# A change to a kernel

A Trainium2 kernel in raw Bass. Each change is traced through the code before it is run; then its result is given, and at the end why.

## The inputs

From the reference program:

~~~python
D_MODEL = 1024
BATCH = 1
SEQ = 2048
DEPTH = 1
PL_DIM = 256
MIX_WIDTH = D_MODEL
DIFF_WIDTH = MIX_WIDTH // 2
RWKV_WIDTH = MIX_WIDTH - DIFF_WIDTH
DIFF_HEAD_DIM = 64
DIFF_HEADS = DIFF_WIDTH // (2 * DIFF_HEAD_DIM)
RWKV_HEAD = 64
RWKV_HEADS = RWKV_WIDTH // RWKV_HEAD
D_DECAY_LORA = 64
D_AAA_LORA = 64
D_GATE_LORA = 160
IN_COLS = 3 * DIFF_WIDTH + 3 * RWKV_WIDTH
ROPE_THETA = 10000.0
Q_BLOCK = 128
NORM_EPS = 1e-6
SUBLN_EPS = 1e-5
GN_EPS = 64e-5
N_GROUPS = 4
EXPERTS_PER_GROUP = 8
N_EXPERTS = N_GROUPS * EXPERTS_PER_GROUP
TOP_K = 2
D_EXPERT = 512
MOE_BLOCK = 128
MAX_POS_OFFSET = 1024
kernel_name = "hymba_diffattn_rwkv7_hmoe_block"
~~~

The reference program's inputs, by name, type and shape:

~~~text
x: float32 [1, 2048, 1024]
p: float32 [1, 1, 2048, 256]
positions: int32 [1, 2048]
attn_norm_g: float32 [1, 1024]
w_in: float32 [1, 1024, 3072]
q_norm_g: float32 [1, 64]
k_norm_g: float32 [1, 64]
lambda_q1: float32 [1, 64]
lambda_k1: float32 [1, 64]
lambda_q2: float32 [1, 64]
lambda_k2: float32 [1, 64]
diff_out_g: float32 [1, 128]
mu_rkv: float32 [1, 3, 512]
mu_wag: float32 [1, 3, 1024]
w0: float32 [1, 512]
w_lora_a: float32 [1, 1024, 64]
w_lora_b: float32 [1, 64, 512]
a0: float32 [1, 512]
a_lora_a: float32 [1, 1024, 64]
a_lora_b: float32 [1, 64, 512]
g_lora_a: float32 [1, 1024, 160]
g_lora_b: float32 [1, 160, 512]
k_k: float32 [1, 512]
k_a: float32 [1, 512]
r_k: float32 [1, 8, 64]
gn_w: float32 [1, 512]
gn_b: float32 [1, 512]
w_out: float32 [1, 1024, 1024]
moe_norm_g: float32 [1, 1024]
w_group: float32 [1, 1024, 4]
w_expert_router: float32 [1, 4, 1024, 8]
w_gate: float32 [1, 32, 1024, 512]
w_up: float32 [1, 32, 1024, 512]
w_down: float32 [1, 32, 512, 1024]
w_pl: float32 [1, 256, 1024]
pl_norm_g: float32 [1, 1024]
pl_gate_norm_g: float32 [1, 1024]
w_pl_gate: float32 [1, 1024, 1024]
~~~

## The kernel

This version passes the check below. Parts that the changes do not touch are left out, as marked.

~~~python
import math
from contextlib import ExitStack, nullcontext
import numpy as np
import concourse.bass as bass
from concourse import mybir
F32 = mybir.dt.float32
I32 = mybir.dt.int32
BF16 = mybir.dt.bfloat16
U32 = mybir.dt.uint32
ALU = mybir.AluOpType
ACT = mybir.ActivationFunctionType
AX = mybir.AxisListType
P = 128
SEQ, D = 2048, 1024
# ... lines 15 to 17 left out
RW = 512
# ... lines 19 to 21 left out
DH = 64
# ... lines 23 to 25 left out
BANK = 512
# ... lines 27 to 33 left out
def phase_project(nc, t, ident):
# ... lines 35 to 47 left out
    Z = {key: n for n, key in enumerate(order)}
    NAMES = (("zr",), ("q", "k"), ("v",), ("zk", "zv"))
    BANKS = 4
    def by_scalar(key):
        return key[0] in ("g", "q") or (key[0] == "v" and key[1] % 2 == 0)
    ACT_EV = {key: n + 1 for n, key in enumerate(k for k in order if by_scalar(k))}
    DVE_EV = {key: n + 1 for n, key in enumerate(k for k in order if not by_scalar(k))}
# ... lines 55 to 59 left out
    with ExitStack() as ctx:
# ... lines 61 to 130 left out
        def _(sp):
# ... lines 132 to 148 left out
            def store(key):
                n, (name, i) = STAGED[key], key
                rows = slice(i * P, (i + 1) * P)
                if name == "v":
                    dst = t["v"][rows, :]
                elif name[0:2] in MIXED:
                    c = MIXED.index(name[0:2])
                    now = t["zn"] if name in MIXED else t["zr"][1:SEQ + 1, :]
                    dst = now[rows, c * BANK:(c + 1) * BANK]
                else:
                    dst = t["lo"][("w", "a", "g").index(name), rows, :]
# ... lines 160 to 259 left out
        def _(act):
# ... lines 261 to 266 left out
            def square(i):
                act.wait_ge(x_in[i % 2], 16 * (i // 2 + 1))
                nc.scalar.activation(junk[:], x_sb[i % 2][:], ACT.Square, accum_out=ss[:, i % 2:i % 2 + 1]).then_inc(ss_done, 1)
            def raw(i):
# ... lines 271 to 273 left out
                nc.scalar.copy(hT[s][:, 0:4, 0:1], hT[1 - s][:, 0:4, P:P + 1]).then_inc(hTa, 1)
            def high(i):
# ... lines 276 to 280 left out
                nc.scalar.copy(hs[i % 3][:, 0, :, :].bitcast(F32R), hT[i % 2][:, :, 1:P + 1]).then_inc(h_high, 1)
# ... lines 282 to 287 left out
            def evac(key):
                act.wait_ge(z_done, Z[key] + 1)
                wait_free_stage(act, key)
                n = STAGED[key]
                nc.scalar.copy(stage[n % Z_STAGES][:], pZ[:, Z[key] % BANKS, :]).then_inc(ev_act, 1)
                act.wait_ge(ev_act, ACT_EV[key])
                act.sem_inc(staged[n % Z_STAGES], 1)
            def lora_out(i):
                for name in ("w", "a"):
                    n = STAGED[(name, i)]
                    act.wait_ge(ev_dve, DVE_EV[(name, i)])
# ... lines 299 to 306 left out
            for i in range(TILES):
# ... lines 308 to 317 left out
                if i == 2:
# ... lines 319 to 322 left out
                    nc.scalar.activation(cos_t[:], turns, ACT.Sin, bias=half_pi[:], scale=-1.0).then_inc(s_trig, 1)
            lora_out(TILES - 1)
            def q_turned(i):
                act.wait_ge(qkT_psum, i + 1)
                act.wait_ge(qT_out, 16 * i)
                nc.scalar.copy(qkT[:, 0:4, :], pT[:, 0, :].rearrange("p (k n) -> p k n", k=4)).then_inc(qkTa, 1)
            for i in range(TILES):
# ... lines 330 to 333 left out
                nc.scalar.copy(qk[s][:, 0:BANK], pZ[:, Z[("q", i)] % BANKS, :]).then_inc(ev_act, 1)
                act.wait_ge(ev_act, ACT_EV[("q", i)])
                act.wait_ge(ev_dve, DVE_EV[("k", i)])
                act.wait_ge(qss_done, i)
                nc.scalar.activation(qsq[:].rearrange("p g d -> p (g d)"), qk[s], ACT.Square).then_inc(sq_done, 1)
# ... lines 339 to 350 left out
        def _(dve):
            def split(n):
# ... lines 353 to 355 left out
                nc.vector.tensor_tensor(part(1), landing(n), part(0), ALU.subtract).then_inc(w_low, 1)
# ... lines 357 to 366 left out
            def low(i):
                dve.wait_ge(h_high, i + 1)
                part = lambda k: hs[i % 3][:, k, :, :].bitcast(F32R)
                nc.vector.tensor_tensor(part(1), hT[i % 2][:, :, 1:P + 1], part(0), ALU.subtract).then_inc(h_low, 1)
            def evac(key):
                n = STAGED[key]
                dve.wait_ge(z_done, Z[key] + 1)
                wait_free_stage(dve, key)
                bank = pZ[:, Z[key] % BANKS, :]
                if key[0] in ("w", "a"):
                    nc.vector.tensor_tensor(stage[n % Z_STAGES][:], bank, bias[:, ("w", "a").index(key[0]), :], ALU.add).then_inc(ev_dve, 1)
                else:
                    nc.vector.tensor_copy(stage[n % Z_STAGES][:], bank).then_inc(ev_dve, 1)
                    dve.wait_ge(ev_dve, DVE_EV[key])
                    dve.sem_inc(staged[n % Z_STAGES], 1)
            def evac_mixed(name, i):
                now, past = STAGED[(name, i)], STAGED[(name + "_past", i)]
                bank = pZ[:, Z[(name, i)] % BANKS, :]
# ... lines 385 to 389 left out
                nc.vector.tensor_tensor(stage[now % Z_STAGES][:], bank, stage[past % Z_STAGES][:], ALU.subtract).then_inc(ev_dve, 1)
                dve.wait_ge(ev_dve, DVE_EV[(name, i)])
                dve.sem_inc(staged[past % Z_STAGES], 1)
                dve.sem_inc(staged[now % Z_STAGES], 1)
            def mix_lora():
# ... lines 395 to 400 left out
                nc.vector.tensor_tensor(wl[:, :, 0, :], wl[:, :, 0, :], wl[:, :, 1, :], ALU.subtract).then_inc(s_wl_rdy, 1)
# ... lines 402 to 463 left out
            def rotate(i):
                s, h = i % 2, DH // 2
                q3 = qn[s].rearrange("p (g d) -> p g d", d=DH)
                dve.wait_ge(ev_act, ACT_EV[("q", i)])
# ... lines 468 to 477 left out
                nc.vector.tensor_reduce(qss[:], qsq[:], AX.X, ALU.add).then_inc(qss_done, 1)
# ... lines 479 to 485 left out
                nc.vector.tensor_tensor(q3, q3, qrs[:].unsqueeze(2).broadcast_to([P, 16, DH]), ALU.mult).then_inc(rot_done, 1)
            for i in range(TILES):
                dve.wait_ge(z_done, Z[("k", i)] + 1)
                nc.vector.tensor_copy(qk[i % 2][:, BANK:D], pZ[:, Z[("k", i)] % BANKS, :]).then_inc(ev_dve, 1)
                dve.wait_ge(ev_dve, DVE_EV[("k", i)])
# ... lines 491 to 505 left out
        def _(pe):
# ... lines 507 to 513 left out
            def free_bank(key):
                n = Z[key] - BANKS
                if n >= 0:
                    if by_scalar(order[n]):
                        pe.wait_ge(ev_act, ACT_EV[order[n]])
                    else:
                        pe.wait_ge(ev_dve, DVE_EV[order[n]])
                return pZ[:, Z[key] % BANKS, :]
            def chunk(p, i, name, c):
                m = p * TILES + i
                bank = free_bank((name, i))
# ... lines 525 to 611 left out
def phase_attention(nc, t, ident, spent=()):
# ... lines 613 to 634 left out
    with ExitStack() as ctx:
        sb = lambda n, s, d=F32: ctx.enter_context(nc.sbuf_tensor(n, s, d))
        sem = lambda n: t["semctx"].enter_context(nc.semaphore(n))
# ... lines 638 to 715 left out
        def _(act):
            act.wait_ge(lam_s, 1)
            nc.scalar.activation(lexp[:], lsum[:], ACT.Exp).then_inc(lam_e, 1)
# ... lines 719 to 723 left out
            def rescale(g):
                c = CH[g] - 1
                for m in range(2):
                    nc.scalar.activation(fac[g % 2][:, 0:c, m], nmax[g % 2][:, 0:c, m], ACT.Exp,
                                         bias=nmax[g % 2][:, c, m:m + 1], scale=-1.0).then_inc(fac_done, 1)
# ... lines 729 to 734 left out
            def copy_aT(g, u):
# ... lines 736 to 739 left out
                nc.scalar.copy(aT[n % 2][:, 0:U[g][u]], pT[:, 0:U[g][u]]).then_inc(Tc_done, 1)
            def take_o(g):
# ... lines 742 to 744 left out
                nc.scalar.activation(o_n[g % 4][:], pO[:], ACT.Copy, scale=rden[g % 4][:, 0:1]).then_inc(on_done, 1)
# ... lines 746 to 762 left out
        def _(dve):
# ... lines 764 to 771 left out
            nc.vector.tensor_reduce(lsum[:], lprod[:], AX.X, ALU.add).then_inc(lam_s, 1)
# ... lines 773 to 777 left out
            def maxima(n):
# ... lines 779 to 781 left out
                if c == 0:
                    nc.vector.tensor_reduce(now, scores_of(n, W[g][c]), AX.X, ALU.max, negate=True).then_inc(max_done, 1)
# ... lines 784 to 899 left out
HV = 8
CK = 64
DECAY = math.exp(-0.5)
GN_EPS = 64e-5
LEVELS = (1, 2, 4, 8, 16, 32)
class Events:
    def __init__(self, sem, names):
        self.sem, self.at = sem, {n: k + 1 for k, n in enumerate(names)}
        assert len(self.at) == len(names)
        self.n, self.seen = len(names), 0
    def value(self, name, step):
        return self.nth(self.at[name], step)
    def nth(self, k, step):
        return step * self.n + (self.n + k)
    def in_order(self, name):
# ... lines 915 to 934 stand in the diff
def bank_of(name):
    return MAIN_JOBS.index(name) % BANKS if name in MAIN_JOBS else BANKS + PREP_JOBS.index(name) % 2
def before_in_bank(name):
    k = PE_JOBS.index(name)
    for back, names in ((0, PE_JOBS[:k]), (1, PE_JOBS[k:])):
        same = [other for other in names if bank_of(other) == bank_of(name)]
        if same:
            return same[-1], back
def phase_rwkv(nc, t, ident):
    with ExitStack() as ctx:
        sb = lambda n, s, d=F32: ctx.enter_context(nc.sbuf_tensor(n, s, d))
        sem = lambda n: t["semctx"].enter_context(nc.semaphore(n))
        two = lambda n, s, d=F32: [sb(f"{n}{k}", s, d) for k in range(2)]
        z = two("c_z", [P, 3 * RW]); rkv = two("c_rkv", [P, 3 * RW])
        sig = two("c_sig", [P, RW]); a = two("c_a", [P, RW]); g = two("c_g", [P, RW])
        k_k = sb("c_kk", [P, RW]); k_a = sb("c_ka", [P, RW]); r_k = sb("c_rk", [P, RW])
        gn_w = sb("c_gnw", [P, RW]); gn_b = sb("c_gnb", [P, RW])
        Pt = sb("c_P", [P, RW]); iP = sb("c_invP", [P, RW]); cumsb = sb("c_cum", [P, RW]); Pex = sb("c_Pex", [P, RW])
        kk0 = sb("c_kk0", [P, RW]); sq = sb("c_sq", [P, RW]); kp = sb("c_kp", [P, RW]); kkn = sb("c_kkn", [P, RW]); bb = sb("c_b", [P, RW])
        rk = sb("c_rkp", [P, RW]); bon = sb("c_bon", [P, HV]); ssk = sb("c_ssk", [P, HV]); rsk = sb("c_rsk", [P, HV])
        AD = two("c_AD", [P, 2, HV, DH])
        Bh = two("c_Bh", [P, RW]); Kh = two("c_Kh", [P, RW]); Rh = sb("c_Rh", [P, RW]); V = two("c_V", [P, RW]); bv = two("c_bv", [P, RW])
        cT = two("c_cT", [P, 4, 4, P])
        pc = two("c_pc", [P, 4, 2])
        AR1 = two("c_AR1", [P, HV, 2, CK]); AR2 = two("c_AR2", [P, HV, 2, CK])
        T = two("c_T", [P, HV, CK])
# ... lines 961 to 963 left out
        S = [two(f"c_S{k}", [P, 4, DH]) for k in range(2)]
# ... lines 965 to 970 left out
        cs_p = sem("C_masks"); passed = sem("C_passed")
        PE = Events(sem("C_pe"), PE_JOBS); AC = Events(sem("C_act"), ACT_EV)
        DV = Events(sem("C_dve"), DVE_EV); PO = Events(sem("C_pool"), POOL_EV)
        block = ctx.enter_context(nc.Block())
        def bank(name):
            return ps[:, bank_of(name), :]
# ... lines 977 to 991 left out
        def heads(ap):
            return ap.rearrange("p (h d) -> p h d", d=DH)
        @block.sync
        def _(sp):
            for dst, name in ((k_k, "k_k"), (k_a, "k_a"), (r_k, "r_k"), (gn_w, "gn_w"), (gn_b, "gn_b")):
                src = t[name].rearrange("h n -> (h n)") if name == "r_k" else t[name]
                sp.dma_start(dst[:], src.partition_broadcast(P)).then_inc(par, 16)
            def load(i, s):
                sp.dma_start(z[s][:], t["zn"][bass.ds(i * P, P), :]).then_inc(z_in[s], 16)
                sp.dma_start(rkv[s][:], t["zr"][bass.ds(i * P, P), :]).then_inc(z_in[s], 16)
                sp.dma_start(sig[s][:], t["lo"][0, bass.ds(i * P, P), :]).then_inc(z_in[s], 16)
# ... lines 1003 to 1005 left out
            sp.sem_inc(o_out, 16)
            sp.dma_start(g[0][:], t["lo"][2, 0:P, :]).then_inc(g_in[0], 16)
            sp.dma_start(g[1][:], t["lo"][2, P:2 * P, :]).then_inc(g_in[1], 16)
            def step(i, s, what, j):
                if "tail" in what:
                    sp.wait_ge(PO.sem, PO.value("out", i))
                    sp.dma_start(t["mix"][bass.ds((i - 1) * P, P), RW:2 * RW], yo[:]).then_inc(o_out, 16)
                    if "prep" in what:
                        sp.dma_start(g[1 - s][:], t["lo"][2, bass.ds((i + 1) * P, P), :]).then_inc(g_in[1 - s], 16)
            def reload(i, s):
                sp.wait_ge(PO.sem, PO.value("bv", i - 1))
                sp.wait_ge(DV.sem, DV.value("bon", i - 1))
                sp.wait_ge(AC.sem, AC.value("vcopy", i - 1))
# ... lines 1019 to 1032 left out
        def _(pool):
# ... lines 1034 to 1059 left out
            def step(i, s, what, j):
                n = 1 - s
                def ev(name, make):
                    if group(name) in what:
                        PO.in_order(name)
                        make().then_inc(PO.sem, 1)
                    else:
                        PO.in_order(name)
                        pool.drain().then_inc(PO.sem, 1)
                def mul(out, x0, x1, op=ALU.mult):
                    return lambda: pool.tensor_tensor(out, x0, x1, op)
                real = "prep" in what
                r_, k_, v_ = (slice(c * RW, (c + 1) * RW) for c in range(3))
                if real:
                    pool.wait_ge(z_in[n], nth(i + 1, j, 1) * 64 + 64)
                    pool.tensor_tensor(rkv[n][:, k_], rkv[n][:, k_], z[n][:, k_], ALU.add)
                    pool.drain()
# ... lines 1077 to 1107 stand in the diff
                    pool.drain()
                    pool.tensor_tensor(tiny[:], tiny[:], cst[:, 1, :], ALU.add)
                    pool.drain()
                ev("rsy", mul(rsy[:], tiny[:], cst[:, 2, :], ALU.pow))
                if "tail" in what:
                    pool.wait_ge(DV.sem, DV.value("yn", i))
                    pool.wait_ge(g_in[n], nth(i - 1, j, 0) * 16 + 16)
                    pool.wait_ge(o_out, i * 16)
                    pool.tensor_tensor(yo[:], y[:], gn_w[:], ALU.mult)
                    pool.drain()
# ... lines 1118 to 1121 left out
                if real:
                    pool.wait_ge(DV.sem, DV.value("bon", i))
                ev("bv", lambda: pool.tensor_tensor(heads(bv[n][:]), heads(rkv[n][:, 2 * RW:3 * RW]), bon[:].unsqueeze(2).broadcast_to([P, HV, DH]), ALU.mult))
# ... lines 1125 to 1127 left out
        def _(act):
            act.wait_ge(cs_p, 1)
            def step(i, s, what, j):
                n = 1 - s
                def ev(name, make, *waits):
                    if group(name) in what:
                        for e, other in waits:
                            act.wait_ge(e.sem, e.value(other, i))
                        AC.in_order(name)
                        make().then_inc(AC.sem, 1)
                    else:
                        AC.in_order(name)
                        act.drain().then_inc(AC.sem, 1)
                def evac(name, out, src=None, waits=()):
                    b = bank(name)
                    ev(name, lambda: nc.scalar.copy(out, src(b) if src else b), (PE, name), *waits)
                def four(b):
                    return b.rearrange("p (h n) -> p h n", h=4)
                def narrow(b):
                    return b[:, 0:4 * CK].rearrange("p (h n) -> p h n", h=4)
                def tr(level):
                    evac(f"Tr{level}", TP[:].rearrange("p j c n -> p (j c n)"))
                def w_(f):
# ... lines 1151 to 1193 stand in the diff
            dve.wait_ge(cs_p, 1)
            nc.vector.tensor_scalar(bits[:, 0, :], bits[:, 0, :], CK - 1, None, ALU.bitwise_and)
            dve.drain()
            nc.vector.tensor_tensor(bits[:, 2, :], bits[:, 0, :], bits[:, 1, :], ALU.bitwise_xor)
            dve.drain()
            for b in range(len(LEVELS)):
                nc.vector.tensor_scalar(lv[:, b, :], bits[:, 2, :], b, None, ALU.logical_shift_right)
                nc.vector.tensor_scalar(bits[:, 1, :], bits[:, 0, :], b, 1, ALU.logical_shift_right, ALU.bitwise_and)
                dve.drain()
                nc.vector.tensor_scalar(lv[:, b, :], lv[:, b, :], 1.0, None, ALU.is_equal)
# ... lines 1204 to 1207 left out
            def step(i, s, what, j):
                n = 1 - s
                started = not (isinstance(i, int) and i < 0)
                def ev(name, make, *waits):
                    if group(name) in what:
                        for e, other in waits:
                            dve.wait_ge(e.sem, e.value(other, i))
                        if name[:2] in ("G3", "TX"):
                            dve.sem_inc(passed, 1)
                        DV.in_order(name)
                        make().then_inc(DV.sem, 1)
                    else:
                        DV.in_order(name)
                        dve.drain().then_inc(DV.sem, 1)
                def fill_T(name, level, f):
                    def make():
                        src = bank(name)[:, 0:4 * CK].rearrange("p (h n) -> p h n", h=4)
                        m = lv[:, level, :].unsqueeze(1).broadcast_to([P, 4, CK])
                        return nc.vector.copy_predicated(T[s][:, half(f), :], m, src)
                    ev(name, make, (PE, name))
                def masked(name, dst, f):
                    ev(name, lambda: nc.vector.tensor_tensor(dst[s][:, half(f), :, :].rearrange("p h k n -> p h (k n)"),
                                                             bank(name).rearrange("p (h n) -> p h n", h=4),
                                                             maskC[:].rearrange("p k n -> p (k n)").unsqueeze(1).broadcast_to([P, 4, P]), ALU.mult),
# ... lines 1232 to 1241 stand in the diff
                    dve.wait_ge(PO.sem, PO.value("kk0", i))
                    dve.wait_ge(z_in[n], nth(i + 1, j, 1) * 64 + 64)
# ... lines 1244 to 1256 stand in the diff
                    def mn():
                        b = bank(f"MN{c}")
                        nc.vector.tensor_tensor(MT[:, c, :, :], b[:, 0:4 * DH].rearrange("p (a d) -> p a d", d=DH),
# ... lines 1260 to 1286 stand in the diff
                def mean():
                    nc.vector.tensor_reduce(s1[:], heads(y[:]), AX.X, ALU.add)
                    dve.drain()
                    return nc.vector.tensor_scalar(s1[:], s1[:], 1.0 / DH, None, ALU.mult)
# ... lines 1291 to 1302 stand in the diff
        def _(pe):
            pe.wait_ge(cs_p, 1)
            def step(i, s, what, j):
                n = 1 - s
                first = isinstance(i, int) and i < 0
                def ready(names, waits):
                    asked = list(waits)
                    for name in names:
                        last, back = before_in_bank(name)
# ... lines 1312 to 1318 left out
                    pe.sem_inc(passed, 1)
                def skipped(name):
# ... lines 1321 to 1323 left out
                    pe.drain().then_inc(PE.sem, 1)
                    return True
                def job(name, make, *waits):
                    if not skipped(name):
                        ready((name,), waits)
                        PE.in_order(name)
                        make(bank(name)).then_inc(PE.sem, 1)
                def two_jobs(names, make, *waits):
                    if skipped(names[0]):
                        skipped(names[1])
                        return
                    ready(names, waits)
                    for n_ in range(8):
                        for k, name in enumerate(names):
                            last = make(bank(name), k, n_)
                            if n_ == 7:
                                PE.in_order(name)
                                last.then_inc(PE.sem, 1)
                def each(name, hs, mm, *waits):
                    def make(b):
                        for h in hs:
                            last = mm(b, h)
                        return last
                    job(name, make, *waits)
                def chunked(name, hs, mm, *waits):
                    def make(b):
                        for h in hs:
                            for r in CHUNKS:
                                last = mm(b[r], h, r)
                        return last
                    job(name, make, *waits)
# ... lines 1355 to 1358 left out
                def cum(b):
                    return nc.tensor.matmul(b, maskG[:, 1, :], sig[n][:], start=True, stop=True)
                def chunk_ends(b):
# ... lines 1362 to 1372 left out
                def g12(name, kind):
                    def make(b, k, n_):
                        j, r, rows = n_ // 2, CHUNKS[n_ % 2], slice(DH * k, DH * k + DH)
                        return nc.tensor.matmul(b[r, j * P:(j + 1) * P], cT[s][rows, j, kind, r], cT[s][rows, j, 0:2, r], start=True, stop=True)
                    two_jobs((name + "a", name + "b"), make)
                def tr(level):
                    def make(b):
                        for p in range(4):
                            last = nc.tensor.transpose(b[:, p * P:(p + 1) * P], T[s][:, 2 * p:2 * p + 2, :].rearrange("p h n -> p (h n)"), ident[:])
                        return last
                    job(f"Tr{level}", make, (DV, "G3b" if level == 0 else f"TX{level}b", 0))
                def x_(level, f):
                    r = CHUNKS[AB.index(f)]
                    each(f"X{level}{f}", range(HV), lambda b, h: nc.tensor.matmul(cols(b[at(h)], h // 2, CK), AR1[s][r, h, 0, :], T[s][r, h, :], start=True, stop=True),
                         (DV, "G1b" if level == 1 else f"TX{level - 1}b", 0))
                def tx(level, f):
                    def make(b):
                        for h in hs_of(f):
                            for c, r in enumerate(CHUNKS):
                                last = nc.tensor.matmul(cols(b[r], h // 2, CK), TP[at(h), h // 2, c, :], X[at(h), c, h // 2, :], start=True, stop=True)
                        return last
                    job(f"TX{level}{f}", make, (AC, f"X{level}b", 0), (AC, f"Tr{level - 1}", 0))
                def w_(f):
                    chunked(f"W{f}", hs_of(f), lambda b, h, r: nc.tensor.matmul(cols(b, h // 2, P), TT[n][r, h, :], AD[n][r, :, h, :], start=True, stop=True),
                            (AC, "Tr5", 1))
                def mn(b, c, h):
                    r, o, col, hc = CHUNKS[c], at(h), (h // 2) * DH, slice(h * DH, h * DH + DH)
                    nc.tensor.matmul(b[o, col:col + DH], WU[r, h, 0, :], Bh[n][r, hc], start=True, stop=True)
                    nc.tensor.matmul(b[o, 4 * DH + col:4 * DH + col + DH], Bh[n][r, hc], WU[r, h, 1, :], start=True, stop=False)
                    return nc.tensor.matmul(b[o, 4 * DH + col:4 * DH + col + DH], Kh[n][r, hc], V[n][r, hc], start=False, stop=True)
                def rt(b, c, h):
                    r = CHUNKS[c]
                    return nc.tensor.matmul(b[at(h), (h // 2) * CK:(h // 2 + 1) * CK], WU[r, h, 0, :], AR1[n][r, h, 1, :], start=True, stop=True)
                def y0(b, h):
                    for r in CHUNKS:
                        nc.tensor.matmul(cols(b[r], h, DH), AR1[n][r, h, 1, :], WU[r, h, 1, :], start=True, stop=False)
                    for r in CHUNKS:
                        last = nc.tensor.matmul(cols(b[r], h, DH), AR2[n][r, h, 1, :], V[n][r, h * DH:(h + 1) * DH], start=False, stop=True)
                    return last
                def s_(c):
                    each(f"S{c}", range(HV), lambda b, h: nc.tensor.matmul(b[at(h), (h // 2) * DH:(h // 2 + 1) * DH], MT[at(h), c, h // 2, :], S[n][c][at(h), h // 2, :], start=True, stop=True),
                         (DV, f"MN{c}", 0), *(((DV, "S0", 0),) if c else ((DV, "S1", 1),)))
                def y_(b, k, n_):
                    j, c, rows = n_ // 2, n_ % 2, slice(DH * k, DH * k + DH)
                    return nc.tensor.matmul(cols(b[CHUNKS[c]], j, DH), RpT[rows, j, CHUNKS[c]], S[n][c][rows, j, :], start=True, stop=True)
                def d_(b, h, r):
                    return nc.tensor.matmul(cols(b, h, DH), AR2[s][r, h, 0, :], V[s][r, h * DH:(h + 1) * DH], start=True, stop=True)
                def t_(p):
                    def make(b):
# ... lines 1422 to 1428 stand in the diff
                def level(l):
# ... lines 1430 to 1441 stand in the diff
            for i in range(1, TILES - 1):
                step(i, i % 2, {"main", "tail", "prep"}, None)
            step(TILES - 1, 1, {"main", "tail"}, None)
            step(TILES, 0, {"tail"}, None)
def half(f):
    return slice(AB.index(f), HV, 2)
def hs_of(f):
    return range(AB.index(f), HV, 2)
GROUPS, PER_GROUP = 4, 8
# ... lines 1451 to 1475 left out
def load_matrix(sp, t, dst, name, e, landed):
    sp.dma_start(dst, t[name][bass.ds(e, 1)].rearrange("o (k p) n -> p (o k) n", p=P)).then_inc(landed, 16)
# ... lines 1478 to 1504 left out
def phase_out(nc, t, ident, logits):
    with ExitStack() as ctx:
        sb = lambda n, s, d=F32: ctx.enter_context(nc.sbuf_tensor(n, s, d))
        sem = lambda n: t["semctx"].enter_context(nc.semaphore(n))
# ... lines 1509 to 1521 left out
        passed = sem("D_passed")
        block = ctx.enter_context(nc.Block())
        @block.sync
        def _(sp):
# ... lines 1526 to 1542 left out
            def step(i, s):
# ... lines 1544 to 1547 left out
                sp.dma_start(t["y"][bass.ds(i * 2 * P + BLOCKS // 2 * P, 2 * P), :].rearrange("(b p) n -> p b n", p=P),
                             zeros[:].unsqueeze(1).broadcast_to([P, 2, D])).then_inc(z_out, 16)
# ... lines 1550 to 1562 left out
        def _(pool):
            pool.memset(zeros[:], 0.0).then_inc(zeroed, 1)
            rsqrt = Rsqrt(pool, sb, "d_rsqrt", sem("D_rsqrt"))
            def step(i, s):
                pool.wait_ge(ss_done, i + 1)
                pool.sem_inc(passed, 1)
# ... lines 1569 to 1571 left out
        def _(act):
# ... lines 1573 to 1575 left out
            def copy_hT(i):
                act.wait_ge(hT_psum, i + 1)
                nc.scalar.copy(h2T[:, 0:4, :], p_hT[:, 0, :].rearrange("p (k n) -> p k n", k=4)).then_inc(hT_a, 1)
# ... lines 1579 to 1583 left out
            def step(i, s):
# ... lines 1585 to 1592 left out
                nc.scalar.activation(h2[s][:], x1[s][:], ACT.Square, accum_out=ss[:, s:s + 1]).then_inc(ss_done, 1)
# ... lines 1594 to 1596 left out
        def _(dve):
# ... lines 1598 to 1604 left out
            def copy_logits(i):
                dve.wait_ge(lg_psum, i + 1)
                nc.vector.tensor_copy(logits[:, bass.ds(i, 1), :], p_l[:, 0:GROUPS + EXPERTS].unsqueeze(1)).then_inc(lg_sb, 1)
# ... lines 1608 to 1612 left out
            def step(i, s):
# ... lines 1614 to 1625 left out
                dve.sem_inc(x1_done, 1)
# ... lines 1627 to 1676 left out
def phase_route(nc, t, logits, wts, dest, ids, tab, ends, order, wgu, wd, gu_in, dn_in):
    with ExitStack() as ctx:
        sb = lambda n, s, d=F32: ctx.enter_context(nc.sbuf_tensor(n, s, d))
        sem = lambda n: t["semctx"].enter_context(nc.semaphore(n))
# ... lines 1681 to 1688 left out
        before = sb("r_before", [P, P]); ones = sb("r_ones", [P, P])
# ... lines 1690 to 1707 left out
        def _(sp):
            for landed in gu_in + dn_in:
                sp.sem_inc(landed, 16)
# ... lines 1711 to 1716 left out
        def _(pool):
# ... lines 1718 to 1726 left out
            pool.sem_inc(s_c, 1)
        @block.scalar
        def _(act):
            act.wait_ge(s_gm, 1)
            nc.scalar.activation(gex[:], gex[:], ACT.Exp).then_inc(s_ge, 1)
            act.wait_ge(s_d, 1)
            nc.scalar.activation(diff[:], diff[:], ACT.Exp).then_inc(s_de, 1)
# ... lines 1734 to 1746 left out
        def _(dve):
# ... lines 1748 to 1762 left out
            tt(gex[:], logits[:, :, 0:GROUPS], gmax[:, :, 0:1].broadcast_to(s4), ALU.subtract).then_inc(s_gm, 1)
# ... lines 1764 to 1783 left out
            tt(diff[:].unsqueeze(2), emax[:, :, 1:2], emax[:, :, 0:1], ALU.subtract).then_inc(s_d, 1)
# ... lines 1785 to 1848 left out
            for q in range(4):
# ... lines 1850 to 1853 left out
                dve.sem_inc(s_ohs, 1)
# ... lines 1855 to 1913 left out
def phase_experts(nc, t, ident, ids, tab, ends, order, wgu, wd, gu_in, dn_in, w_plg, fin):
    with ExitStack() as ctx:
        sb = lambda n, s, d=F32: ctx.enter_context(nc.sbuf_tensor(n, s, d))
        sem = lambda n: t["semctx"].enter_context(nc.semaphore(n))
# ... lines 1918 to 1928 left out
        passed = sem("E_passed"); passed_sp = sem("E_passed_sp"); gu_ready = sem("E_gate_up_ready"); dn_ready = sem("E_down_ready")
# ... lines 1930 to 1933 left out
        def _(sp):
            for turn in range(PRELOADED, EXPERTS):
                s, n = gu_slot(turn), turn // SLOTS
                e = sp.value_load(order[0:1, turn:turn + 1], min_val=0, max_val=EXPERTS - 1)
                if turn >= SLOTS:
# ... lines 1939 to 1942 left out
                    sp.sem_inc(passed_sp, 1)
# ... lines 1944 to 1949 left out
                sp.sem_inc(passed_sp, 1)
# ... lines 1951 to 1955 left out
            sp.sem_inc(passed_sp, 1)
# ... lines 1957 to 1974 left out
        def _(pool):
            def gather(i):
                if known(i) != 0:
                    pool.wait_ge(xT_psum, i)
                    pool.sem_inc(passed, 1)
                pool.tensor_copy(idx[:], ids[:, bass.ds(i, 1)]).then_inc(idx_ready, 1)
                pool.wait_ge(idx_ready, i + 1)
                pool.sem_inc(passed, 1)
                pool.indirect_dma_start(x[:], None, t["h2"], bass.IndirectOffsetOnAxis(ap=idx[:], axis=0)).then_inc(x_in, 16)
            def loaded(i, loads, row, ready):
                for s, landed in enumerate(loads):
                    count = pool.value_load(tab[0:1, row + s, bass.ds(i, 1)], min_val=16, max_val=32 * EXPERTS)
                    pool.wait_ge(landed, count)
                    pool.sem_inc(passed, 1)
                pool.sem_inc(ready, 1)
# ... lines 1990 to 1993 left out
            def tail(i):
                pool.wait_ge(y_out, i * 16 + 16)
                pool.sem_inc(passed, 1)
                pool.wait_ge(x_in, i * 16 + 32)
                pool.sem_inc(passed, 1)
# ... lines 1999 to 2002 left out
        def _(act):
# ... lines 2004 to 2036 left out
            def copy_y(i):
# ... lines 2038 to 2040 left out
                nc.scalar.copy(y[:].rearrange("p (a n) -> p a n", a=2), p_y[:]).then_inc(y_done, 1)
# ... lines 2042 to 2115 left out
        def _(pe):
# ... lines 2117 to 2130 left out
            def gate_up(i):
# ... lines 2132 to 2134 left out
                for g in range(8):
# ... lines 2136 to 2138 left out
                    bank = (p_g, p_u)[g // 4]
# ... lines 2140 to 2169 left out
    sem = lambda n: t["semctx"].enter_context(nc.semaphore(n))
# ... lines 2171 to 2180 left out
        sem = lambda n: t["semctx"].enter_context(nc.semaphore(n))
# ... lines 2182 to 2446 left out
~~~

## The check

Each version is built for the chip and then run in the instruction-level simulator with its race detector on. The run must end, and the outputs must be finite and agree with the reference within bounds. A version can fail by a data race, a semaphore race, a deadlock, NaN or inf, wrong values, a read of memory that it has not written, or a refusal by the build. The simulator fills memory that was never written with NaN and refuses most reads of bytes that still belong to an earlier tile.

## Change 1, to the kernel above

~~~diff
--- before.py
+++ after.py
@@ -915,20 +915,20 @@
         assert self.at[name] == self.seen % self.n + 1, (name, self.seen % self.n)
         self.seen += 1
 AB = "ab"
-PE_JOBS = ["cum", "G3a", "G3b", "G1a", "G1b",
+PE_JOBS = ["cum", "G3a", "G3b", "G1a", "G1b", "G2a", "G2b",
            "Tr0", "X1a", "X1b", "Wa", "TX1a", "TX1b", "Wb",
-           "Tr1", "X2a", "X2b", "G2a", "G2b", "TX2a", "TX2b", "MN0", "MN1",
-           "Tr2", "X3a", "X3b", "RT0", "RT1", "TX3a", "TX3b", "Y0", "S0",
-           "Tr3", "X4a", "X4b", "S1", "Ya", "Yb", "TX4a", "TX4b", "D", "pc",
-           "Tr4", "X5a", "X5b", "T0", "T1", "TX5a", "TX5b", "T2", "T3", "Tr5"]
+           "Tr1", "X2a", "X2b", "MN0", "MN1", "TX2a", "TX2b",
+           "Tr2", "X3a", "X3b", "S0", "RT0", "RT1", "TX3a", "TX3b", "Y0", "S1", "Ya", "Yb",
+           "Tr3", "X4a", "X4b", "pc", "TX4a", "TX4b", "T0",
+           "Tr4", "X5a", "X5b", "T1", "D", "TX5a", "TX5b", "T2", "T3", "Tr5"]
 PREP_JOBS = ("cum", "pc", "T0", "T1", "T2", "T3")
 TAIL = ("Wa", "Wb", "MN0", "MN1", "RT0", "RT1", "Y0", "S0", "S1", "Ya", "Yb", "sqy", "s1", "yc", "s2", "yn", "ysum", "rsy", "out")
 PREP = PREP_JOBS + ("P", "cumsb", "Pex", "sqk", "vcopy", "kp", "ssk", "kkn", "Ah", "Bh", "bon", "T_init", "rkv", "kk0", "rsk", "ex", "b", "Kh", "Rh", "rk", "bv")
-ACT_EV = ["P", "cumsb", "Tr0", "X1a", "X1b", "Wa", "sqk", "Wb", "Tr1", "X2a", "X2b", "Pex", "Tr2", "X3a", "X3b", "Y0",
-          "Tr3", "X4a", "X4b", "D", "sqy", "pc", "vcopy", "Tr4", "X5a", "X5b", "T0", "T1", "T2", "T3", "Tr5"]
-DVE_EV = ["G3a", "G3b", "G1a", "G1b", "TX1a", "TX1b", "kp", "ssk", "G2a", "G2b", "TX2a", "TX2b", "MN0", "MN1", "kkn", "RT0", "RT1", "TX3a", "TX3b",
-          "S0", "S1", "Ya", "Yb", "TX4a", "TX4b", "s1", "yc", "Ah", "Bh", "s2", "TX5a", "TX5b", "bon", "yn"]
-POOL_EV = ["kk0", "rkv", "rsk", "ex", "b", "Kh", "Rh", "rk", "T_init", "rsy", "bv", "out"]
+ACT_EV = ["Tr0", "X1a", "X1b", "Wa", "Wb", "Tr1", "P", "cumsb", "X2a", "X2b", "sqk", "Tr2", "X3a", "X3b", "Y0", "Pex",
+          "Tr3", "X4a", "X4b", "pc", "Tr4", "sqy", "X5a", "X5b", "T0", "T1", "T2", "T3", "Tr5", "vcopy", "D"]
+DVE_EV = ["G3a", "G3b", "G1a", "G1b", "G2a", "G2b", "TX1a", "TX1b", "kp", "TX2a", "TX2b", "MN0", "MN1", "ssk", "S0", "TX3a", "TX3b",
+          "bon", "RT0", "RT1", "kkn", "S1", "Ya", "Yb", "Bh", "Ah", "TX4a", "TX4b", "s1", "yc", "s2", "TX5a", "TX5b", "yn"]
+POOL_EV = ["kk0", "ex", "rkv", "Rh", "rk", "rsk", "T_init", "b", "Kh", "rsy", "bv", "out"]
 MAIN_JOBS = [n for n in PE_JOBS if n not in PREP_JOBS]
 BANKS = 6
 CHUNKS = (slice(0, CK), slice(CK, 2 * CK))
@@ -1077,31 +1077,29 @@
                 ev("kk0", mul(kk0[:], rkv[n][:, k_], k_k[:]))
                 if real:
                     pool.tensor_tensor(rkv[n][:, r_], rkv[n][:, r_], z[n][:, r_], ALU.add)
+                    pool.wait_ge(AC.sem, AC.value("cumsb", i))
+                ev("ex", mul(cumsb[:], cumsb[:], sig[n][:], ALU.subtract))
                 ev("rkv", mul(rkv[n][:, v_], rkv[n][:, v_], z[n][:, v_], ALU.add))
                 pool.drain()
+                ev("Rh", mul(Rh[:], rkv[n][:, r_], Pt[:]))
+                if real:
+                    pool.wait_ge(DV.sem, DV.value("kp", i))
+                    pool.tensor_tensor(rk[:], rkv[n][:, r_], kp[:], ALU.mult)
+                    pool.drain()
+                ev("rk", mul(rk[:], rk[:], r_k[:]))
                 if real:
                     pool.wait_ge(DV.sem, DV.value("ssk", i))
                 ev("rsk", mul(rsk[:], ssk[:], cst[:, 2, :], ALU.pow))
                 if real:
-                    pool.wait_ge(AC.sem, AC.value("cumsb", i))
-                ev("ex", mul(cumsb[:], cumsb[:], sig[n][:], ALU.subtract))
+                    pool.wait_ge(PE.sem, PE.value("Tr5", i - 1)) if not (isinstance(i, int) and i < 0) else None
+                    pool.sem_inc(passed, 1)
+                ev("T_init", lambda: pool.tensor_copy(T[n][:], i64[:].unsqueeze(1).broadcast_to([P, HV, CK])))
                 if real:
                     pool.wait_ge(DV.sem, DV.value("kkn", i))
                 ev("b", mul(bb[:], kkn[:], a[n][:]))
                 if real:
-                    pool.wait_ge(DV.sem, DV.value("kp", i))
-                    pool.wait_ge(AC.sem, AC.value("P", i))
                     pool.wait_ge(PE.sem, PE.value("MN1", i))
                 ev("Kh", mul(Kh[n][:], kp[:], iP[:]))
-                ev("Rh", mul(Rh[:], rkv[n][:, 0:RW], Pt[:]))
-                if real:
-                    pool.tensor_tensor(rk[:], rkv[n][:, 0:RW], kp[:], ALU.mult)
-                    pool.drain()
-                ev("rk", mul(rk[:], rk[:], r_k[:]))
-                if real:
-                    pool.wait_ge(PE.sem, PE.value("Tr5", i - 1)) if not (isinstance(i, int) and i < 0) else None
-                    pool.sem_inc(passed, 1)
-                ev("T_init", lambda: pool.tensor_copy(T[n][:], i64[:].unsqueeze(1).broadcast_to([P, HV, CK])))
                 if "tail" in what:
                     pool.wait_ge(DV.sem, DV.value("s2", i))
                     pool.tensor_tensor(tiny[:], s2[:], cst[:, 0, :], ALU.mult)
@@ -1151,43 +1149,43 @@
                     evac(f"W{f}", WU[:, half(f), :, :].rearrange("p h a d -> p h (a d)"), four)
                 def x_(level, f):
                     evac(f"X{level}{f}", X[:, AB.index(f), :, :], narrow)
+                def t_(p):
+                    evac(f"T{p}", cT[n][:, p, :, :], lambda b: b.rearrange("p (k n) -> p k n", k=4), ((DV, "RT1"),))
+                tr(0)
+                x_(1, "a")
+                x_(1, "b")
+                w_("a")
+                w_("b")
+                tr(1)
                 if "prep" in what:
                     act.wait_ge(PE.sem, PE.value("cum", i))
-                    act.wait_ge(PO.sem, PO.value("Rh", i - 1)) if not (isinstance(i, int) and i < 0) else None
+                    act.wait_ge(PO.sem, PO.value("Kh", i - 1)) if not (isinstance(i, int) and i < 0) else None
                     act.wait_ge(DV.sem, DV.value("Bh", i - 1)) if not (isinstance(i, int) and i < 0) else None
                     nc.scalar.activation(Pt[:], bank("cum"), ACT.Exp, scale=-DECAY)
                 ev("P", lambda: nc.scalar.activation(iP[:], bank("cum"), ACT.Exp, scale=DECAY))
                 ev("cumsb", lambda: nc.scalar.copy(cumsb[:], bank("cum")))
-                tr(0)
-                x_(1, "a")
-                x_(1, "b")
-                w_("a")
-                ev("sqk", lambda: nc.scalar.activation(sq[:], kk0[:], ACT.Square), (PO, "kk0"))
-                w_("b")
-                tr(1)
                 x_(2, "a")
                 x_(2, "b")
-                ev("Pex", lambda: nc.scalar.activation(Pex[:], cumsb[:], ACT.Exp, scale=-DECAY), (PO, "ex"))
+                ev("sqk", lambda: nc.scalar.activation(sq[:], kk0[:], ACT.Square), (PO, "kk0"))
                 tr(2)
                 x_(3, "a")
                 x_(3, "b")
                 evac("Y0", Y0[:])
+                ev("Pex", lambda: nc.scalar.activation(Pex[:], cumsb[:], ACT.Exp, scale=-DECAY), (PO, "ex"))
                 tr(3)
                 x_(4, "a")
                 x_(4, "b")
-                evac("D", AD[s][:, 1, :, :], heads)
-                ev("sqy", lambda: nc.scalar.activation(sq[:], y[:], ACT.Square), (DV, "yc"))
                 ev("pc", lambda: nc.scalar.activation(pc[n][:], bank("pc")[:, 0:8].rearrange("p (a c) -> p a c", c=2), ACT.Exp, scale=-DECAY),
                    (PE, "pc"), (DV, "S1"))
-                ev("vcopy", lambda: nc.scalar.copy(V[n][:], rkv[n][:, 2 * RW:3 * RW]), (PO, "rkv"), (PE, "Y0"))
-                def t_(p):
-                    evac(f"T{p}", cT[n][:, p, :, :], lambda b: b.rearrange("p (k n) -> p k n", k=4), ((DV, "RT1"),))
                 tr(4)
+                ev("sqy", lambda: nc.scalar.activation(sq[:], y[:], ACT.Square), (DV, "yc"))
                 x_(5, "a")
                 x_(5, "b")
                 for p in range(4):
                     t_(p)
                 evac("Tr5", TT[s][:], lambda b: b.rearrange("p (h n) -> p h n", h=HV))
+                ev("vcopy", lambda: nc.scalar.copy(V[n][:], rkv[n][:, 2 * RW:3 * RW]), (PO, "rkv"), (PE, "Y0"))
+                evac("D", AD[s][:, 1, :, :], heads)
             steps(act, step)
         @block.vector
         def _(dve):
@@ -1232,10 +1230,19 @@
                        (PE, name))
                 if "main" in what:
                     dve.wait_ge(PO.sem, PO.value("T_init", i - 1))
+                def state(c):
+                    def make():
+                        nc.vector.tensor_tensor(St[:], bank(f"S{c}")[:, 0:4 * DH].rearrange("p (a d) -> p a d", d=DH), NN[:, c, :, :], ALU.add)
+                        dve.drain()
+                        dst = S[n][1] if c == 0 else S[s][0]
+                        return nc.vector.tensor_tensor(dst[:], St[:], pc[n][:, :, c:c + 1].broadcast_to([P, 4, DH]), ALU.mult)
+                    ev(f"S{c}", make, (PE, f"S{c}"))
                 for f in AB:
                     fill_T(f"G3{f}", 0, f)
                 for f in AB:
                     masked(f"G1{f}", AR1, f)
+                for f in AB:
+                    masked(f"G2{f}", AR2, f)
                 for f in AB:
                     fill_T(f"TX1{f}", 1, f)
                 if "prep" in what:
@@ -1244,13 +1251,6 @@
                     nc.vector.scalar_tensor_tensor(kp[:], a[n][:], -1.0, k_a[:], ALU.add, ALU.mult)
                     dve.drain()
                 ev("kp", lambda: nc.vector.scalar_tensor_tensor(kp[:], kp[:], 1.0, rkv[n][:, RW:2 * RW], ALU.add, ALU.mult))
-                if "prep" in what:
-                    dve.wait_ge(AC.sem, AC.value("sqk", i))
-                    nc.vector.tensor_reduce(ssk[:], heads(sq[:]), AX.X, ALU.add)
-                    dve.drain()
-                ev("ssk", lambda: nc.vector.tensor_scalar(ssk[:], ssk[:], 1e-24, None, ALU.max))
-                for f in AB:
-                    masked(f"G2{f}", AR2, f)
                 for f in AB:
                     fill_T(f"TX2{f}", 2, f)
                 for c in range(2):
@@ -1260,27 +1260,28 @@
                                                 i64[:].unsqueeze(1).broadcast_to([P, 4, DH]), ALU.add)
                         return nc.vector.tensor_copy(NN[:, c, :, :], b[:, 4 * DH:8 * DH].rearrange("p (a d) -> p a d", d=DH))
                     ev(f"MN{c}", mn, (PE, f"MN{c}"))
-                ev("kkn", lambda: nc.vector.tensor_tensor(heads(kkn[:]), heads(kk0[:]), rsk[:].unsqueeze(2).broadcast_to([P, HV, DH]), ALU.mult),
-                   (PO, "rsk"))
+                if "prep" in what:
+                    dve.wait_ge(AC.sem, AC.value("sqk", i))
+                    nc.vector.tensor_reduce(ssk[:], heads(sq[:]), AX.X, ALU.add)
+                    dve.drain()
+                ev("ssk", lambda: nc.vector.tensor_scalar(ssk[:], ssk[:], 1e-24, None, ALU.max))
+                state(0)
+                for f in AB:
+                    fill_T(f"TX3{f}", 3, f)
+                ev("bon", lambda: nc.vector.tensor_reduce(bon[:], heads(rk[:]), AX.X, ALU.add), (PO, "rk"))
                 for c, r in enumerate(CHUNKS):
                     ev(f"RT{c}", lambda: nc.vector.tensor_tensor(RpT[:, :, r], bank(f"RT{c}")[:, 0:4 * CK].rearrange("p (a n) -> p a n", a=4),
                                                                  cT[n][:, :, 1, r], ALU.add), (PE, f"RT{c}"))
-                def state(c):
-                    def make():
-                        nc.vector.tensor_tensor(St[:], bank(f"S{c}")[:, 0:4 * DH].rearrange("p (a d) -> p a d", d=DH), NN[:, c, :, :], ALU.add)
-                        dve.drain()
-                        dst = S[n][1] if c == 0 else S[s][0]
-                        return nc.vector.tensor_tensor(dst[:], St[:], pc[n][:, :, c:c + 1].broadcast_to([P, 4, DH]), ALU.mult)
-                    ev(f"S{c}", make, (PE, f"S{c}"))
-                fill_T("TX3a", 3, "a")
-                fill_T("TX3b", 3, "b")
-                state(0)
+                ev("kkn", lambda: nc.vector.tensor_tensor(heads(kkn[:]), heads(kk0[:]), rsk[:].unsqueeze(2).broadcast_to([P, HV, DH]), ALU.mult),
+                   (PO, "rsk"))
                 state(1)
                 if "tail" in what:
                     dve.wait_ge(PO.sem, PO.value("out", i - 1))
                 for f in AB:
                     ev(f"Y{f}", lambda: nc.vector.tensor_tensor(heads(y[:])[:, half(f), :], bank(f"Y{f}")[:, 0:4 * DH].rearrange("p (h n) -> p h n", h=4),
                                                                 heads(Y0[:])[:, half(f), :], ALU.add), (PE, f"Y{f}"), (AC, "Y0"))
+                ev("Bh", lambda: nc.vector.tensor_tensor(Bh[n][:], bb[:], iP[:], ALU.mult), (PO, "b"), (PE, "MN1"))
+                ev("Ah", lambda: nc.vector.scalar_tensor_tensor(AD[n][:, 0, :, :], heads(kkn[:]), -1.0, heads(Pex[:]), ALU.mult, ALU.mult), (AC, "Pex"), (PE, "Wb"))
                 for f in AB:
                     fill_T(f"TX4{f}", 4, f)
                 dve.drain()
@@ -1291,12 +1292,9 @@
                 ev("s1", mean)
                 dve.drain()
                 ev("yc", lambda: nc.vector.tensor_tensor(heads(y[:]), heads(y[:]), s1[:].unsqueeze(2).broadcast_to([P, HV, DH]), ALU.subtract))
-                ev("Ah", lambda: nc.vector.scalar_tensor_tensor(AD[n][:, 0, :, :], heads(kkn[:]), -1.0, heads(Pex[:]), ALU.mult, ALU.mult), (AC, "Pex"), (PE, "Wb"))
-                ev("Bh", lambda: nc.vector.tensor_tensor(Bh[n][:], bb[:], iP[:], ALU.mult), (PO, "b"), (PE, "MN1"))
                 ev("s2", lambda: nc.vector.tensor_reduce(s2[:], heads(sq[:]), AX.X, ALU.add), (AC, "sqy"))
                 for f in AB:
                     fill_T(f"TX5{f}", 5, f)
-                ev("bon", lambda: nc.vector.tensor_reduce(bon[:], heads(rk[:]), AX.X, ALU.add), (PO, "rk"))
                 ev("yn", lambda: nc.vector.tensor_tensor(heads(y[:]), heads(y[:]), rsy[:].unsqueeze(2).broadcast_to([P, HV, DH]), ALU.mult), (PO, "rsy"))
             steps(dve, step)
         @block.tensor
@@ -1422,7 +1420,7 @@
                         for k, src in enumerate((AD[n][:, 0, 2 * p:2 * p + 2, :].rearrange("p h d -> p (h d)"), Rh[:, p * P:(p + 1) * P], Bh[n][:, p * P:(p + 1) * P], Kh[n][:, p * P:(p + 1) * P])):
                             last = nc.tensor.transpose(b[:, k * P:(k + 1) * P], src, ident[:])
                         return last
-                    job(f"T{p}", make, (DV, "Bh", 0), (PO, "Rh", 0))
+                    job(f"T{p}", make, (DV, "Ah", 0), (PO, "Kh", 0))
                 each("G3a", hs_of("a"), g3, (AC, "T3", 1))
                 each("G3b", hs_of("b"), g3)
                 g12("G1", 2)
@@ -1430,12 +1428,13 @@
                     tr(l - 1); x_(l, "a"); x_(l, "b")
                 def filled(l):
                     tx(l, "a"); tx(l, "b")
+                g12("G2", 3)
                 level(1); w_("a"); filled(1); w_("b")
-                level(2); g12("G2", 3); filled(2); two_jobs(("MN0", "MN1"), mn, (AC, "Wb", 0))
-                level(3); two_jobs(("RT0", "RT1"), rt); filled(3); each("Y0", range(HV), y0); s_(0)
-                level(4); s_(1); two_jobs(("Ya", "Yb"), y_, (DV, "RT1", 0), (DV, "S0", 0)); filled(4)
-                chunked("D", range(HV), d_, (DV, "G2b", 0), (AC, "vcopy", 1)); job("pc", chunk_ends)
-                level(5); t_(0); t_(1); filled(5); t_(2); t_(3)
+                level(2); two_jobs(("MN0", "MN1"), mn, (AC, "Wb", 0)); filled(2)
+                level(3); s_(0); two_jobs(("RT0", "RT1"), rt); filled(3)
+                each("Y0", range(HV), y0); s_(1); two_jobs(("Ya", "Yb"), y_, (DV, "RT1", 0), (DV, "S0", 0))
+                level(4); job("pc", chunk_ends); filled(4); t_(0)
+                level(5); t_(1); chunked("D", range(HV), d_, (DV, "G2b", 0), (AC, "vcopy", 1)); filled(5); t_(2); t_(3)
                 chunked("Tr5", range(HV), lambda b, h, r: nc.tensor.matmul(cols(b, h, CK), T[s][r, h, :], i64[r, :], start=True, stop=True), (DV, "TX5b", 0))
             step(-1, 1, {"prep"}, None)
             step(0, 0, {"main", "prep"}, None)
~~~

### Trace

1. The hunks, in order.
   - Job lists: `PE_JOBS`, `ACT_EV`, `DVE_EV` and `POOL_EV` are reordered, which renumbers the events and changes `bank_of`.
   - Pool: `ex`, `Rh`, `rk` and `T_init` move up, and `b` and `Kh` move down. The separate waits on `P` and on `kp` before `Kh` go.
   - Act: `P`, `cumsb` move after `Tr1`; `sqk`, `Pex`, `pc`, `sqy` move; `vcopy` and `D` go last. The wait on `Rh` of i-1 becomes `Kh` of i-1.
   - Vector: `state`, `G2`, `ssk`, `bon`, `kkn`, `Bh` and `Ah` move, with `Bh` now before `Ah`.
   - Tensor: `T{p}` waits on `Ah` and `Kh`; the main sequence is reordered.

2. Does each emission order match its list, as `in_order` asserts? PE runs G3, G1, G2, Tr0, X1, Wa, TX1, Wb, Tr1, X2, MN, TX2, Tr2, X3, S0, RT, TX3, Y0, S1, Y, Tr3, X4, pc, TX4, T0, Tr4, X5, T1, D, TX5, T2, T3, Tr5. That is the list. ACT ends `Tr5, vcopy, D` in both places. DVE and Pool also match, so no assertion is tripped.

3. Banks, from `MAIN_JOBS.index(name) % BANKS` with 44 main jobs.
   - G3a to G2b take 0 to 5. Tr0=0, X1a=1, X1b=2, Wa=3, TX1a=4, TX1b=5. Wb=0, Tr1=1, X2a=2, X2b=3, MN0=4, MN1=5.
   - The tail end is TX4b=0, Tr4=1, X5a=2, X5b=3, D=4, TX5a=5, TX5b=0, Tr5=1.
   - The predecessor of Wa is G1b (bank 3, same step), of G2a it is D (bank 4, step before), and of Wb it is Tr0 (bank 0).
   - Prep jobs alternate between 6 and 7: cum 6, pc 7, T0 6, T1 7.

4. Pool `Rh` no longer sits behind the wait for `MN1`. Can it overwrite `Rh` while T3 of i-1 is being transposed? Pool waits `AC.value("cumsb", i)`. ACT reached that only after `PE.value("cum", i)`, and `cum` follows T3 of i-1 on PE. The Trainium skill states that matmuls complete in program order. The same `cumsb` wait covers `Pt` and `iP`, which precede it on the FIFO ACT queue. `Rh` reads `r_` after a `pool.drain()`.

5. `rk` waits `kp`, and `bv` of i-1 waited on `bon` of i-1, so the old `rk` has been consumed. `Kh` reads `kp` under that same wait. `b` waits `kkn`; DVE issues that behind `Bh` of i-1, the previous reader of `bb`. These reuses are ordered.

6. `Bh` now precedes `Ah`, so ACT's wait on `Bh` of i-1 does not itself protect `Pex`. ACT's T0 evacuation of i-1 waits PE T0, which waited `(DV, "Ah", 0)`; that protects it. ACT's wait on `Kh` of i-1 lies after `ex` and `Rh` in `POOL_EV`, so Pool is done with `cumsb`, `Pt` and `iP`.

7. Does `sq` collide between `sqk` and `sqy`? `sqy` waits `yc`, which DVE issues after `ssk`. `sqk` of i waits `kk0` of i, which Pool issues after `rsy` of i-1, and that waited `s2`. The alternation is closed.

8. Deadlock candidates. `bon` needs `rk`, which needs `kp`, earlier on DVE. `kkn` needs `rsk`, which needs `ssk`, also earlier. T0 needs `Ah` and `Kh`: `Ah` needs `Pex`, before Tr3 on ACT, and `Kh` needs `MN1`, before T0 on PE. D waits only for `vcopy` of i-1. ACT drains X5 before T0, and T2 waits T0's evacuation while TX5 already lies ahead on PE. No cycle appears.

9. Input reloading waits `bv`, `bon` and `vcopy` of i-1. Moving `bon` earlier still leaves it after `kp`, DVE's reader of `a` and `rkv`. `bv` follows Pool's other readers, and ACT's progress covers PE `cum`.

10. The move of `D` to the end of ACT needs its reader. `evac("D", AD[s][:, 1, :, :], heads)` writes `AD[s]` at step i. At step i+1, `w_` reads `AD[n][r, :, h, :]`, the same buffer, both halves, under one explicit wait: `(AC, "Tr5", 1)`. Formerly D (20th) preceded Tr5 (31st) in `ACT_EV`, so that wait included D. Now Tr5 is 29th, vcopy 30th and D 31st. The wait can be met two events before D is copied.

11. Does something else cover it in a middle step, say i=5? G2a is real, comes before Wa on PE, and its bank predecessor is D of step 4. `ready` calls `before_in_bank`, whose result for G2a is `("D", 1)`. Although the lines that turn this into a wait are left out, it would have to wait for D's evacuation in order to reuse bank 4. So middle steps are ordered by the bank reuse.

12. The last trip is `step(TILES, 0, {"tail"}, None)`. G2a is a main job and `skipped` takes it, ending with `pe.drain().then_inc(PE.sem, 1)` rather than `ready`. Its wait on D is therefore gone as far as the printed lines show. Wa is in `TAIL` and is real, with s=0 and n=1.
    - Step TILES-1 has s=1 and includes "main", so ACT really writes `AD[1][:, 1]` there.
    - Wa of step TILES reads `AD[1]`.

13. Remaining waits of that Wa: Tr5 of TILES-1, and the bank predecessor G1b of step TILES on DVE. Could G1b's count imply D? On DVE, G1b is skipped with `dve.drain()`, which orders DVE only. The last waits of DVE in step TILES-1 are for `sqy`, TX5 and `rsy`; `rsy` depends on `s2`. None depends on ACT's D. Wb's predecessor Tr0 on ACT would imply D, but Wb comes after Wa. Skipped Tr0 and X1 on PE drain PE alone. PE's D job is complete, yet that orders nothing about ACT's copy out of PSUM into `AD`.

14. Timing there: after Tr5's increment, ACT does a drain for the skipped `vcopy`, then copies 512 columns. By the skill's figure for a PSUM-source ScalarE operation, that copy is roughly 172+512 cycles at 1.2 GHz, about 570 ns. PE has only skipped jobs before Wa, so the read and write can overlap. Lines 1321 to 1323 of `skipped` are left out, but nothing printed puts an ACT wait in it.

15. Weighing. List orders, banks, Pool and DVE reuse, and the wait cycles all close. The one fault is in the closing tail step: PE `Wa` reads `AD[1][:, 1]` with no ordering after ACT's `D` copy of step TILES-1, because Tr5 now precedes D and the G2a bank wait that hides this elsewhere is skipped. The forecast is a data race on SBUF buffer `AD`; stale values would be a secondary consequence.

Verdict before the run: it fails with a data race (chance of passing: 17 in 100).

### Result

The version failed with a data race.

~~~text
RaceCondition: Single-core race (core 0)
READ(c_AD1) without proper synchronization with prior op WRITE(c_AD1) which is Activation instruction #1351, but this READ is only synchronized with Activation instructions through #1350.
Prior Instruction I-13146 : ACT TensorCopy wait:S[C_pe]>=845 out=[dt.float32@c_AD1_set+512:[[1024, 128], [1, 512]]] in=[dt.float32@p_ring_set+2048:[[4096, 128], [1, 512]]]  update:S[C_act]++1
Current Instruction I-22494 :  PE Matmult out=[dt.float32@p_ring_set+1536:[[4096, 64], [1, 128]]] in=[dt.float32@c_AD1_set:[[1024, 64], [512, 2], [1, 64]], dt.float32@c_TT1_set:[[512, 64], [1, 64]]] start_tensor_calc=True stop_tensor_calc=True tile_size=(64, 64) tile_position=(0, 0) 
~~~

## Trying a fix

Steps 10, 12 and 13 found this: PE count 845 is `D` of step 15, Activation #1351 writes `c_AD1_set+512`, and the matmul at `p_ring_set+1536` is `Wa`, synchronized only through #1350. `w_` must wait for `D`, whose count also includes `Tr5`.

~~~diff
--- before.py
+++ after.py
@@ -1393,5 +1393,5 @@
                 def w_(f):
                     chunked(f"W{f}", hs_of(f), lambda b, h, r: nc.tensor.matmul(cols(b, h // 2, P), TT[n][r, h, :], AD[n][r, :, h, :], start=True, stop=True),
-                            (AC, "Tr5", 1))
+                            (AC, "D", 1))
                 def mn(b, c, h):
                     r, o, col, hc = CHUNKS[c], at(h), (h // 2) * DH, slice(h * DH, h * DH + DH)
~~~

`D` is the last name in `ACT_EV`, so one wait covers the copies into `AD`, `TT` and both halves of the read, also in the closing tail step. `Wa` is skipped in step 0, and PE's own `D` precedes the awaited copy, so no cycle arises. The other tail reads appear covered by DVE counts or the `Wb` wait. The remaining risk is a second fault that this race hid. Chance of passing: 86 in 100.

The patched version passed the check.

The run confirms that waiting for `D` leaves no fault that the check reports; the patched version was not run on a chip. The patch cures the fault and keeps the change's order. By the printed order, moving `D` back before `Tr5` would also cover the read, but that was not run. That `Wa` is skipped in step 0 rests on the left-out `group`, and "appear covered" was not tested alone.

## Why change 1 failed

Rule, from the message and the Trainium skill's overview: engines are independent, and unsynchronised access to the same memory is a real hazard. A wait on an ACT event covers the earlier events of that in-order queue and none after it. Before the change the copy of `D` stood ahead of `Tr5`, so the old wait covered it in the closing step too. A chip could read a half-written `AD`.

The trace in hindsight. The forecast was right. Steps 10, 12 and 13 decided it. Two false statements: step 8, "D waits only for `vcopy` of i-1", since the call also passes `(DV, "G2b", 0)` and D has a bank predecessor, X4b in bank 4; neither makes a cycle. Step 2, "That is the list", leaves out the leading `cum`, whose call is not printed. Steps 11 and 12 rested on left-out lines of `ready` and `skipped`; the result settles that neither orders the closing `Wa` after D. The patched version passed with that order supplied by `w_`.

To carry over. When events on an in-order queue are reordered, check for each wait on an event which earlier events it silently covered. Check also the first and last trips, where skipped jobs drop the waits that cover it elsewhere.
